# A change to a kernel

A Trainium2 kernel in raw Bass. Each change is traced through the code before it is run; then its result is given, and at the end why.

## The inputs

From the reference program:

~~~python
D_MODEL = 1024
BATCH = 1
SEQ = 1024
DEPTH = 1
MIX_WIDTH = D_MODEL
SB_HEADS = 8
SB_HEAD_DIM = 64
SB_WIDTH = SB_HEADS * SB_HEAD_DIM
SB_SCALE = SB_HEAD_DIM ** -0.5
MLA_HEADS = 4
QK_NOPE = 128
QK_ROPE = 64
V_DIM = 128
Q_LORA = 256
KV_LORA = 128
MLA_WIDTH = MLA_HEADS * V_DIM
MLA_SCALE = (QK_NOPE + QK_ROPE) ** -0.5
ROPE_BASE = 10000.0
IN_COLS = 3 * SB_WIDTH + Q_LORA + KV_LORA + QK_ROPE
D_FF = 4 * D_MODEL
BLOCK_Q = 128
NORM_EPS = 1e-6
_first_inputs = first_inputs
_narrow_inputs = first_inputs
DEPTH_2 = 2
BLOCK = 128
HEAD_DIM = 64
N_HEADS_FOX = 16
N_HEADS_DIL = 16
WIDTH_FOX = N_HEADS_FOX * HEAD_DIM
WIDTH_DIL = N_HEADS_DIL * HEAD_DIM
DIL_PATTERNS = ((128, 1), (512, 4), (2048, 16))
N_HEADS_RET = 4
RET_QK_DIM = 256
RET_V_DIM = 512
RET_CHUNK = 128
ROT_BASE = 10000.0
EPS = 1e-6
NEG = -1e30
N_EVEN = (DEPTH_2 + 1) // 2
N_ODD = DEPTH_2 // 2
EVEN_IN = 4 * WIDTH_FOX + N_HEADS_FOX + 4 * WIDTH_DIL
EVEN_MIX = WIDTH_FOX + WIDTH_DIL
f32 = jnp.float32
def setup_inputs(seed=0):
    out = dict(first_inputs(seed))
    for name, value in second_inputs(seed + 1).items():
        if name != "x":
            out[name + "_2"] = value
    return out
def setup_inputs(seed=0):
    import zlib
    import numpy as np
    out = dict(_drawn_inputs(seed))
    spreads = {}
    factors = {'even_norm_2': 8.0, 'even_b_f_2': 3.947, 'odd_norm_2': 64.0, 'final_norm_2': 7.38}
    for name, (base, spread) in spreads.items():
        noise = np.random.default_rng([zlib.crc32(name.encode()), seed]).standard_normal(out[name].shape)
        drawn = base * np.exp(spread * noise) if base else spread * noise
        out[name] = __import__('jax').numpy.asarray(drawn.astype(out[name].dtype))
    for name, factor in factors.items():
        out[name] = (out[name] * factor).astype(out[name].dtype)
    return out
~~~

## The kernel

This version passes the check below. Parts that the changes do not touch are left out, as marked.

~~~python
from contextlib import ExitStack
import numpy as np
import concourse.bass as bass
from concourse import mybir
ALU = mybir.AluOpType
ACT = mybir.ActivationFunctionType
F32 = mybir.dt.float32
FR = mybir.dt.float32r
BF16 = mybir.dt.bfloat16
I32 = mybir.dt.int32
P = 128
SEQ = 1024
D = 1024
KT = D // P
TT = SEQ // P
HALF = 512
EPS = 1e-6
NEG = -1e30
SB_HEADS, SB_DIM = 8, 64
SB_WIDTH = SB_HEADS * SB_DIM
MLA_HEADS, NOPE, ROPE, V_DIM = 4, 128, 64, 128
Q_LORA, KV_LORA = 256, 128
# ... lines 23 to 30 left out
RET_HEADS, RET_QK, RET_V = 4, 256, 512
# ... lines 32 to 39 left out
        self.sem = sem
        self.base = 0
    def at(self, v):
        return v + self.base
    def close(self, counts):
        self.base += counts
# ... lines 46 to 58 left out
    decay = np.where(late >= 0, gamma[:, None, None] ** np.maximum(late, 0)[None], 0.0) * RET_QK ** -0.5
    rf = np.zeros((P, 2), np.float32)
    i = r % (ROPE // 2)
    rf[:, 0] = (np.float32(10000.0) ** (-(i.astype(np.float32)) / np.float32(ROPE // 2))).astype(np.float32)
    rf[:, 1] = np.where(r % ROPE < ROPE // 2, -1.0, 1.0)
    return dict(causal=causal, dilated=dilated, ret_cos=np.cos(ang).astype(np.float32),
                ret_sin=np.sin(ang).astype(np.float32), decay=decay.astype(np.float32), rope=rf)
def program(nc, x, positions, attn_norm_g, w_in, q_a_norm_g, w_q_b, kv_a_norm_g, w_kv_b, sb_out_norm_g,
            mla_out_norm_g, w_o, mlp_norm_g, w_up, w_down, final_norm_g, even_norm, even_w_in, even_b_f,
            even_w_out, odd_norm, odd_w_in, odd_w_out, final_norm_2, out):
    top = ExitStack()
    def sem(name):
        return Mark(top.enter_context(nc.semaphore(name)))
    def allocator(ctx, stage):
        def sb(name, shape, dt=F32):
            return ctx.enter_context(nc.sbuf_tensor(f"{stage}_{name}", shape, dt))
        return sb
    sb0 = allocator(top, "all")
# ... lines 77 to 82 stand in the diff
    squares_dve = sem("squares_dve")
    mean_sq = sem("mean_sq")
    ln_done = sem("ln_done")
    root = sem("root")
    newton = sem("newton")
    normed = sem("normed")
    turned = sem("turned")
    hi_done = sem("hi_done")
    lo_done = sem("lo_done")
    w_raw = [sem(f"w_raw{i}") for i in range(5)]
    w_go = sem("w_go")
    w_hi = sem("w_hi")
    w_lo = sem("w_lo")
    w_used = sem("w_used")
    dense_done = sem("dense_done")
    dense_out = sem("dense_out")
    added = sem("added")
    doubled = sem("doubled")
# ... lines 101 to 143 left out
    H = nc.dram_tensor("scratch_h", [SEQ, D], F32).ap()
# ... lines 145 to 149 left out
    UH = sb0("u_hi", [P, KT, SEQ], FR)
    UL = sb0("u_lo", [P, KT, SEQ], FR)
    ident = sb0("ident", [P, P])
# ... lines 153 to 155 left out
    x2 = x.rearrange("b s d -> (b s) d")
    out2 = out.rearrange("b s d -> (b s) d")
    flat = lambda g: g.rearrange("a n -> (a n)")
    one = lambda g: g.rearrange("a k n -> (a k) n")
# ... lines 160 to 162 left out
    with nc.Block() as block:
        @block.scalar
        def _(act):
            load_exp_and_ln()
        @block.sync
        def _(sp):
            sp.sem_inc(stored.sem, 16)
        @block.vector
        def _(dve):
            for m in h_out:
                dve.sem_inc(m.sem, 16)
            dve.sem_inc(head_out.sem, 1)
            dve.sem_inc(y_out.sem, 1)
        @block.gpsimd
        def _(pool):
            nc.gpsimd.memset(ident[:], 0.0).then_inc(step_pool.sem, 1)
            nc.gpsimd.memset(mask_causal[:], 0.0).then_inc(step_pool.sem, 1)
            nc.gpsimd.memset(mask_strict[:], 0.0).then_inc(step_pool.sem, 1)
            pool.wait_ge(step_pool.sem, step_pool.at(3))
            nc.gpsimd.affine_select(out=ident[:], in_=ident[:], compare_op=ALU.not_equal, fill=1.0, base=0,
                                    pattern=[[-1, P]], channel_multiplier=1).then_inc(step_pool.sem, 1)
            nc.gpsimd.affine_select(out=mask_causal[:], in_=mask_causal[:], compare_op=ALU.is_ge, fill=NEG,
                                    base=0, pattern=[[-1, P]], channel_multiplier=1)
            nc.gpsimd.affine_select(out=mask_strict[:], in_=mask_strict[:], compare_op=ALU.is_gt, fill=NEG,
                                    base=0, pattern=[[-1, P]], channel_multiplier=1)
            pool.wait_ge(step_pool.sem, step_pool.at(4))
            nc.gpsimd.tensor_copy(ident16[:], ident[:]).then_inc(step_pool.sem, 1)
# ... lines 190 to 197 left out
        nc.scalar.activation(r, ln, ACT.Exp, scale=-0.5).then_inc(root.sem, 1)
# ... lines 199 to 214 left out
    def norm_stage(stage, segments, src=None, resident=None, dest=None, in_place=False, hi=None, lo=None, save=None,
                   ahead=None, opening=True, beside=None):
        ctx = ExitStack()
        sb = allocator(ctx, stage)
        ns = len(segments)
        W = sum(w for _, w, _ in segments)
        groups = [range(k, min(k + 4, W // P)) for k in range(0, W // P, 4)]
        ng = len(groups)
        xt = resident if src is None else sb("x", [P, TT, W])
        turning = hi is not None
        gains = sb("gains", [P, W])
        junk = sb("junk", [P, W])
        xn = sb("xn", [P, 2, W])
        stat = sb("stat", [P, 5, ns, TT])
        ss, v, ln, r, q = (stat[:, i] for i in range(5))
# ... lines 230 to 232 left out
        def place(t, g):
            return (slice(None), slice(groups[g][0], groups[g][-1] + 1), slice(t * P, t * P + P))
        block = nc.Block()
        with block:
            @block.sync
            def _(sp):
                for c0, w, g in segments:
                    sp.dma_start(gains[:, c0:c0 + w], g.partition_broadcast(P)).then_inc(gain_in.sem, 16)
                if src is not None:
                    rows = src.rearrange("(t p) d -> p t d", p=P)
                    for i in range(4):
                        sp.dma_start(xt[:, 2 * i:2 * i + 2, :], rows[:, 2 * i:2 * i + 2, :])\
                            .then_inc(tile_in[i].sem, 16)
                if ahead is not None:
                    w, per, unit = ahead
                    for u in range(w.slots):
                        w_load(sp, w, 0, per, u, unit(0, u))
                if save is not None:
                    sp.dma_start(save.rearrange("(t p) d -> p t d", p=P), xt[:]).then_inc(stored.sem, 16)
                    sp.wait_ge(stored.sem, stored.at(16))
                if dest is not None:
                    to = dest.rearrange("(t p) d -> p t d", p=P)
                    for t in range(TT):
                        sp.wait_ge(normed.sem, normed.at(t + 1))
# ... lines 257 to 260 left out
            def _(pool):
                if ahead is not None:
                    w, per, unit = ahead
                    w_open_pool(pool, w)
                    for u in range(w.slots):
                        w_split(pool, w, 0, per, u, fresh=True)
                if beside is not None:
                    beside(pool)
            @block.scalar
            def _(act):
                for t in range(0, TT, 2):
                    if src is not None:
                        act.wait_ge(tile_in[t // 2].sem, tile_in[t // 2].at(16))
                    if t:
                        act.wait_ge(squares.sem, squares.at(t // 2 * ns))
                    for s, (c0, w, g) in enumerate(segments):
                        nc.scalar.activation(junk[:, c0:c0 + w], xt[:, t, c0:c0 + w], ACT.Square,
                                             accum_out=ss[:, s, t:t + 1]).then_inc(squares.sem, 1)
                rstd_chain_act(act, v, ln, r)
                if turning:
                    for t in range(TT):
                        for g in range(ng):
                            n = ng * t + g
                            act.wait_ge(turned.sem, turned.at(n + 1))
                            nc.scalar.activation(hi[place(t, g)], banks(n), ACT.Copy).then_inc(hi_done.sem, 1)
            @block.vector
            def _(dve):
                for t in range(1, TT, 2):
                    if src is not None:
                        dve.wait_ge(tile_in[t // 2].sem, tile_in[t // 2].at(16))
                    if t > 1:
                        dve.wait_ge(squares_dve.sem, squares_dve.at(t // 2 * ns))
                    for s, (c0, w, g) in enumerate(segments):
                        nc.vector.tensor_tensor_reduce(out=xn[:, 0, c0:c0 + w], in0=xt[:, t, c0:c0 + w],
                                                       in1=xt[:, t, c0:c0 + w], scale=1.0, scalar=0.0, op0=ALU.mult,
                                                       op1=ALU.add, accum_out=ss[:, s, t:t + 1])\
                            .then_inc(squares_dve.sem, 1)
                dve.wait_ge(squares.sem, squares.at(TT // 2 * ns))
                dve.wait_ge(squares_dve.sem, squares_dve.at(TT // 2 * ns))
                for s, (c0, w, g) in enumerate(segments):
                    last = nc.vector.tensor_scalar(v[:, s, :], ss[:, s, :], 1.0 / w, EPS, ALU.mult, ALU.add)
                last.then_inc(mean_sq.sem, 1)
                rstd_chain_dve(dve, v, r, q)
                dve.wait_ge(gain_in.sem, gain_in.at(16 * ns))
                def scale(t):
                    if dest is not None and t >= 2:
                        dve.wait_ge(h_out[t % 2].sem, h_out[t % 2].at(16 * (t // 2 + 1)))
                    for s, (c0, w, g) in enumerate(segments):
                        last = nc.vector.scalar_tensor_tensor(
                            out=xt[:, t, c0:c0 + w] if in_place else xn[:, t % 2, c0:c0 + w], in0=xt[:, t, c0:c0 + w],
                            scalar=r[:, s, t:t + 1], in1=gains[:, c0:c0 + w],
                            op0=ALU.mult, op1=ALU.mult)
                    last.then_inc(normed.sem, 1)
                if src is not None:
                    for i in range(4):
                        dve.wait_ge(tile_in[i].sem, tile_in[i].at(16))
                scale(0)
                scale(1)
                for t in range(TT):
                    if turning:
                        for g in range(ng):
                            n = ng * t + g
                            dve.wait_ge(hi_done.sem, hi_done.at(n + 1))
                            nc.vector.tensor_tensor(lo[place(t, g)], banks(n), hi[place(t, g)].bitcast(F32),
                                                    ALU.subtract).then_inc(lo_done.sem, 1)
                    if t + 2 < TT:
                        scale(t + 2)
            @block.tensor
            def _(pe):
                if ahead is not None:
                    w_open_pe(pe, ahead[0], opening)
                if turning:
                    for t in range(TT):
                        pe.wait_ge(normed.sem, normed.at(t + 1))
                        for g in range(ng):
                            n = ng * t + g
                            if n >= 4:
                                pe.wait_ge(lo_done.sem, lo_done.at(n - 3))
                            for c, k in enumerate(groups[g]):
                                last = nc.tensor.transpose(ps[:, n % 4, c * P:c * P + P],
                                                           xn[:, t % 2, k * P:k * P + P], ident[:])
                            last.then_inc(turned.sem, 1)
        gain_in.close(16 * ns)
        if src is not None:
            for m in tile_in:
                m.close(16)
        if save is not None:
            stored.close(16)
        squares.close(TT // 2 * ns)
        squares_dve.close(TT // 2 * ns)
        rstd_close()
        normed.close(TT)
        if turning:
            turned.close(ng * TT)
            hi_done.close(ng * TT)
            lo_done.close(ng * TT)
# ... lines 357 to 362 stand in the diff
            self.parts = parts
        def __getitem__(self, at):
            rows, s, columns = at
            return self.parts[s][rows, columns]
    class Weights:
        def __init__(self, sb, slots, base=None):
            old = base.slots if base else 0
            self.slots = slots
            raw = sb("w_raw", [P, slots - old, SEQ])
            hi = sb("w_hi", [P, slots - old, SEQ], FR)
            lo = sb("w_lo", [P, slots - old, SEQ], FR)
            self.raw, self.hi, self.lo = (Slots((parts.parts if base else []) + [t[:, s, :] for s in range(slots - old)])
                                          for parts, t in zip((base.raw, base.hi, base.lo) if base else (0, 0, 0),
                                                              (raw, hi, lo)))
    def w_load(sp, w, it, per, u, parts):
        sp.wait_ge(w_lo.sem, w_lo.at(it * per + u + 1))
        for dst, src in parts(w.raw[:, u % w.slots, :]):
            sp.dma_start(dst, src).then_inc(w_raw[u % w.slots].sem, 16)
    def w_open_pool(pool, w):
        pool.sem_inc(w_lo.sem, w.slots)
    def w_open_pe(pe, w, opening=True):
        pe.sem_inc(w_used.sem, w.slots - (1 if opening else 0))
    def w_split(pool, w, it, per, u, loads=1, fresh=False):
        s = u % w.slots
        uses = per // w.slots
        pool.wait_ge(w_raw[s].sem, w_raw[s].at((it * uses + u // w.slots + 1) * 16 * loads))
        if not fresh:
            pool.wait_ge(w_used.sem, w_used.at(it * per + u + 1))
        pool.sem_inc(w_go.sem, 1)
        nc.gpsimd.tensor_copy(w.hi[:, s, :], w.raw[:, s, :]).then_inc(w_hi.sem, 1)
        pool.wait_ge(w_hi.sem, w_hi.at(it * per + u + 1))
        nc.gpsimd.tensor_tensor(w.lo[:, s, :], w.raw[:, s, :], w.hi[:, s, :].bitcast(F32),
                                ALU.subtract).then_inc(w_lo.sem, 1)
    def w_arrived(pe, w, it, per, u):
        pe.wait_ge(w_lo.sem, w_lo.at(it * per + u + 1 + w.slots))
    def w_close(w, rounds, per, opening=True):
        w_lo.close(rounds * per + w.slots)
        w_used.close(rounds * per + w.slots - (1 if opening else 0))
# ... lines 401 to 403 left out
    def w_load_all(sp, w, rounds, per, unit, ahead):
        if not ahead:
            with sp.Fori(0, rounds) as it:
                for u in range(per):
                    w_load(sp, w, it, per, u, unit(it, u))
# ... lines 409 to 427 left out
    def product(dst, lhs, rhs, first, last, opens=False):
# ... lines 429 to 447 left out
    def pair_unit(weight, bases):
        return lambda it, u: cols(weight, it * P + bases[u])
    def out_unit(weight):
        rows = weight.rearrange("(k p) n -> p k n", p=P)
        return lambda it, u: lambda raw: [(raw.rearrange("p (k c) -> p k c", c=HALF),
                                           rows[:, 2 * u:2 * u + 2, bass.ds(it * HALF, HALF)])]
    def mlp_unit(up, down):
        drows = down.rearrange("(k p) n -> p k n", p=P)
        n = HALF // P
        def unit(it, u):
            if u < n:
                return cols(up, it * HALF + u * P)
            half, pair = divmod(u - n, 2)
            return lambda raw: [(raw.rearrange("p (k c) -> p k c", c=HALF),
                                 drows[:, bass.ds(it * n + 2 * pair, 2), half * HALF:(half + 1) * HALF])]
        return unit
    def ret_unit(weight):
        rows = weight.rearrange("(k p) n -> p k n", p=P)
        qk_w, v_w = RET_HEADS * RET_QK, RET_HEADS * RET_V
        def unit(it, u):
            if u < 4:
                a, base = u % 2, qk_w * (u // 2)
                return lambda raw: [(raw.rearrange("p (k c) -> p k c", c=RET_QK),
                                     rows[:, 4 * a:4 * a + 4, bass.ds(it * RET_QK + base, RET_QK)])]
            return cols(weight, it * RET_V + (2 * qk_w + (u - 4) * P if u < 8 else 2 * qk_w + v_w + (u - 8) * P))
        return unit
    def stick_stage(stage, rounds, weight, bases, w):
        ctx = ExitStack()
        sb = allocator(ctx, stage)
        per = 3
        ND = 2 * per
        KN, QN, VN = (sb(name, [P, SEQ]) for name in ("k_next", "q_next", "v_next"))
        NEXT = (KN, QN, VN)
        QHL, KHH, KLO = (sb(name, [P, 2, SEQ], FR) for name in ("q_hi_lo", "k_hi_hi", "k_lo"))
        V = sb("v", [P, 2, TT, P])
# ... lines 483 to 535 left out
        block = nc.Block()
        with block:
            @block.sync
            def _(sp):
                for p in range(1, rounds):
                    for u in range(per):
                        w_load(sp, w, p, per, u, cols(weight, p * P + bases[u]))
# ... lines 543 to 677 left out
            def _(act):
                def take_half(p, n, src):
# ... lines 680 to 688 left out
                    nc.scalar.activation(NEXT[u][:, half * HALF:(half + 1) * HALF], src, ACT.Copy,
                                         scale=SB_DIM ** -0.5 if u == 1 else 1.0).then_inc(dense_out.sem, 1)
# ... lines 691 to 842 left out
    def even_stage(stage, kinds, rounds, weight, bases, b_f, w, after):
        ctx = ExitStack()
        sb = allocator(ctx, stage)
        per = 4
        total = rounds * len(kinds)
        starts = [i * rounds for i in range(len(kinds))]
        QN, KN, VN, GN = (sb(name, [P, SEQ]) for name in ("q_next", "k_next", "v_next", "g_next"))
        NEXT = (QN, KN, VN, GN)
        QHL, KHH, KLO = (sb(name, [P, 2, SEQ], FR) for name in ("q_hi_lo", "k_hi_hi", "k_lo"))
        GT, GE = sb("gT", [P, SEQ]), sb("ge", [P, SEQ])
        NS = 16
        GROUPS = 4
# ... lines 855 to 869 left out
        stat = sb("stat", [P, 4, NS])
# ... lines 871 to 915 left out
        block = nc.Block()
        with block:
            @block.sync
            def _(sp):
                for dst, src in cols(weight, 4 * WIDTH)(f_raw):
                    sp.dma_start(dst, src).then_inc(w_raw[4].sem, 16)
                sp.dma_start(fb[:], b_f).then_inc(table_in.sem, 16)
                for u in range(w.slots, per):
                    w_load(sp, w, 0, per, u, cols(weight, bases[0][u]))
                for i, (start, cs) in enumerate(zip(starts, bases)):
                    with sp.Fori(0 if i else 1, rounds) as it:
                        for u in range(per):
                            w_load(sp, w, it + start if start else it, per, u, cols(weight, it * P + cs[u]))
                sp.wait_ge(w_lo.sem, w_lo.at(total * per + w.slots))
                for u in range(w.slots):
                    for dst, src in after(0, u)(w.raw[:, u, :]):
                        sp.dma_start(dst, src).then_inc(w_raw[u].sem, 16)
# ... lines 933 to 1005 left out
            def _(pe):
# ... lines 1007 to 1107 left out
                def forget():
                    pe.wait_ge(forget_w.sem, forget_w.at(2))
                    hi, lo = (f.rearrange("p b c -> p (b c)") for f in (f_hi, f_lo))
# ... lines 1111 to 1133 left out
            def _(act):
                act.dma_start(dilated[:], tables["dilated"]).then_inc(gain_in.sem, 16)
                def take_half(pair, n, bank):
                    u, half = n // 2, n % 2
                    act.wait_ge(dense_done.sem, dense_done.at(ND * pair + n + 1))
                    nc.scalar.activation(NEXT[u][:, half * HALF:(half + 1) * HALF], ps[:, bank, :], ACT.Copy,
                                         scale=SB_DIM ** -0.5 if u == 0 else 1.0).then_inc(dense_out.sem, 1)
# ... lines 1141 to 1150 left out
                def split_of(pair, hh, i):
                    src, dst = ((QN, QHL), (KN, KHH), (KN, KHH))[i]
                    out_rows = main(1 - hh) if i == 2 else main(hh)
                    nc.scalar.activation(dst[out_rows, hh, :], src[main(hh), :], ACT.Copy).then_inc(split_hi.sem, 1)
                def v_hi(pair, g, bank):
# ... lines 1156 to 1158 left out
                    rows = bank.rearrange("p (t c) -> p t c", c=P)
# ... lines 1160 to 1283 left out
            def _(dve):
# ... lines 1285 to 1303 left out
                def v_lo(pair, g, bank):
                    dve.wait_ge(v_out_act.sem, v_out_act.at(2 * pair + g + 1))
                    rows = bank.rearrange("p (t c) -> p t c", c=P)
# ... lines 1307 to 1436 left out
    def low_stage(stage, weight, C, KR, RC, RS, kept, load_after):
        ctx = ExitStack()
        sb = allocator(ctx, stage)
        w = Weights(sb, 5, kept)
        c0 = 3 * SB_WIDTH
# ... lines 1442 to 1460 left out
        block = nc.Block()
        with block:
            @block.sync
            def _(sp):
                sp.dma_start(pos[:], positions.rearrange("b s -> (b s)").partition_broadcast(P))\
                    .then_inc(step_pos.sem, 16)
                sp.dma_start(rf[:], tables["rope"]).then_inc(step_pos.sem, 16)
                for u in range(5):
                    w_load(sp, w, 0, 5, u, units[u])
                load_after(sp)
                sp.wait_ge(table_in.sem, table_in.at(32))
            @block.gpsimd
            def _(pool):
                w_open_pool(pool, w)
                for u in range(5):
                    w_split(pool, w, 0, 5, u, loads[u])
# ... lines 1477 to 1495 left out
            def _(act):
                act.wait_ge(step_dve.sem, step_dve.at(9))
                nc.scalar.activation(RS[:], A[:], ACT.Sin).then_inc(step_act.sem, 1)
                act.wait_ge(step_dve.sem, step_dve.at(18))
                nc.scalar.activation(RC[:], B[:], ACT.Sin).then_inc(step_act.sem, 1)
                for n in range(6):
                    u, half = n // 2, n % 2
                    act.wait_ge(dense_done.sem, dense_done.at(n + 1))
                    nc.scalar.activation(CT[:, u, half * HALF:half * HALF + HALF], ps[:, n % 6, :], ACT.Copy)\
                        .then_inc(dense_out.sem, 1)
                for t in range(TT):
                    act.wait_ge(turned.sem, turned.at(t + 1))
                    nc.scalar.activation(C[:, t, :], ps[:, 6 + t % 2, 0:3 * P], ACT.Copy).then_inc(hi_done.sem, 1)
                load_exp_and_ln()
# ... lines 1510 to 1568 left out
    def latent_weights(raw, WH, WL, XH, XL):
# ... lines 1570 to 1575 left out
        def split(pool):
# ... lines 1577 to 1579 left out
            for i, (W_, X_) in enumerate(((WH, XH), (WL, XL))):
                pool.wait_ge(step_pool.sem, step_pool.at(1 + i))
                for it in range(2):
                    for k in range(2):
                        v = W_[:, k * QW:(k + 1) * QW].rearrange("p (h c) -> p h c", c=NOPE + ROPE)
                        src = v[:, 2 * it:2 * it + 2, NOPE:NOPE + ROPE]
# ... lines 1586 to 1621 left out
        block = nc.Block()
# ... lines 1623 to 1699 left out
    def latent_stage(stage, QN, KN, QRP, KRH, KRL, V, rows, x, g_sb):
        ctx = ExitStack()
        sb = allocator(ctx, stage)
# ... lines 1703 to 1706 left out
        stat = sb("stat", [P, 4, MLA_HEADS * TT])
        top_, nb, tot, inv = (stat[:, i, :] for i in range(4))
        W = SB_WIDTH
        gains = sb("gains", [P, W])
        junk, xn = sb("junk", [P, W]), sb("xn", [P, 2, W])
        sums = sb("sums", [P, 5, TT])
        ss, v, ln, r, q = (sums[:, i, :] for i in range(5))
# ... lines 1714 to 1752 left out
        block = nc.Block()
        with block:
            @block.sync
            def _(sp):
                sp.dma_start(bias[:], tables["causal"]).then_inc(table_in.sem, 16)
                sp.dma_start(gains[:], g_sb.partition_broadcast(P)).then_inc(gain_in.sem, 16)
                of = OM.rearrange("(t p) d -> p t d", p=P)
                for i in range(4):
                    sp.dma_start(x[:, 2 * i:2 * i + 2, :], of[:, 2 * i:2 * i + 2, 0:W]).then_inc(tile_in[i].sem, 16)
# ... lines 1762 to 1866 left out
            def _(dve):
                def bounded(long, c):
# ... lines 1869 to 1873 left out
                    nc.vector.tensor_tensor_reduce(
                        out=probs_of(long, c), in0=scores_of(long)[:, 0:n], in1=bias[:, (TT - 1 - qt) * P:SEQ],
                        scale=1.0, scalar=-3e38, op0=ALU.add, op1=ALU.max, accum_out=top_[:, s])\
# ... lines 1877 to 1901 left out
                def scale(t):
# ... lines 1903 to 1906 left out
                def lo_of(t):
                    dve.wait_ge(hi_done.sem, hi_done.at(t + 1))
                    at = (slice(None), slice(0, W // P), slice(t * P, t * P + P))
                    nc.vector.tensor_tensor(UL[at], TURN.rearrange("p (k c) -> p k c", c=P), UH[at].bitcast(F32),
                                            ALU.subtract).then_inc(lo_done.sem, 1)
# ... lines 1912 to 1960 left out
    def out_stage(stage, ktiles, weight, residual, X, from_dram, w, ahead):
        ctx = ExitStack()
        sb = allocator(ctx, stage)
        per = ktiles // 2
# ... lines 1965 to 1971 left out
        block = nc.Block()
        with block:
            @block.sync
            def _(sp):
                w_load_all(sp, w, 2, per, out_unit(weight), ahead)
            @block.gpsimd
            def _(pool):
                w_split_all(pool, w, 2, per, ahead)
# ... lines 1980 to 2016 left out
            def _(dve):
                dve.sem_inc(added.sem, TT)
                if from_dram:
                    for k in range(ktiles):
                        dve.wait_ge(hi_done.sem, hi_done.at(k + 1))
                        nc.vector.tensor_tensor(y(k)[1], yraw[:, k % 2, :], y(k)[0].bitcast(F32), ALU.subtract)\
                            .then_inc(lo_done.sem, 1)
                with dve.Fori(0, 2) as it:
                    for t in range(TT):
                        dve.wait_ge(dense_done.sem, dense_done.at(TT * it + t + 1))
                        dve.wait_ge(tile_in[t // 2].sem, tile_in[t // 2].at(16))
                        x_at = X[:, t, bass.ds(it * HALF, HALF)]
                        nc.vector.tensor_tensor(x_at, ps[:, t, :], x_at, ALU.add).then_inc(added.sem, 1)
# ... lines 2030 to 2040 left out
    def mlp_stage(stage, up, down, h, w):
        ctx = ExitStack()
        sb = allocator(ctx, stage)
        GT_ = 4
        rounds = D_FF // (GT_ * P)
        per = 2 * GT_
        XH = sb("hid_hi", [P, GT_, SEQ], FR)
        XL = sb("hid_lo", [P, GT_, SEQ], FR)
        A = sb("relu", [P, 2, HALF])
        B = sb("square", [P, 2, HALF])
        block = nc.Block()
        with block:
            @block.sync
            def _(sp):
                w_load_all(sp, w, rounds, per, mlp_unit(up, down), True)
            @block.gpsimd
            def _(pool):
                w_split_all(pool, w, rounds, per, True)
# ... lines 2059 to 2089 left out
            def _(act):
                with act.Fori(0, rounds) as it:
                    for n in range(8):
                        act.wait_ge(dense_done.sem, dense_done.at(8 * it + n + 1))
                        nc.scalar.activation(A[:, n % 2, :], ps[:, n % 4, :], ACT.Relu).then_inc(relu_done.sem, 1)
                        act.wait_ge(relu_done.sem, relu_done.at(8 * it + n + 1))
                        if n >= 2:
                            act.wait_ge(lo_done.sem, lo_done.at(8 * it + n - 1))
                        nc.scalar.activation(B[:, n % 2, :], A[:, n % 2, :], ACT.Square).then_inc(square_done.sem, 1)
# ... lines 2099 to 2122 left out
    def retention_stage(stage, weight, w):
        ctx = ExitStack()
        sb = allocator(ctx, stage)
        per = 12
# ... lines 2127 to 2133 left out
        V = sb("v", [P, TT, RET_V])
# ... lines 2135 to 2141 left out
        stat = sb("stat", [P, TT, 12])
        S = [ps[:, 0:2, :].rearrange("p b c -> p (b c)"), ps[:, 2:4, :].rearrange("p b c -> p (b c)")]
        block = nc.Block()
        with block:
            @block.sync
            def _(sp):
                sp.dma_start(COS[:], tables["ret_cos"]).then_inc(gain_in.sem, 16)
                sp.dma_start(SIN[:], tables["ret_sin"]).then_inc(gain_in.sem, 16)
                w_load_all(sp, w, RET_HEADS, per, ret_unit(weight), True)
            @block.gpsimd
            def _(pool):
                w_split_all(pool, w, RET_HEADS, per, True)
# ... lines 2154 to 2242 left out
            def _(act):
                with act.Fori(0, RET_HEADS) as it:
# ... lines 2245 to 2277 left out
                    act.dma_start(YT[bass.ds(it * NV, NV), :, :].rearrange("a p t -> p a t"), yT[:])\
                        .then_inc(stored.sem, 16)
                act.wait_ge(stored.sem, stored.at(16 * RET_HEADS))
            @block.vector
            def _(dve):
                dve.wait_ge(gain_in.sem, gain_in.at(32))
                with dve.Fori(0, RET_HEADS) as it:
                    for i, dst in enumerate((Q, K)):
                        for half in range(2):
# ... lines 2287 to 2294 left out
                            nc.vector.tensor_tensor(tmp[:, 0, :], odd, SIN[:, at], ALU.mult).then_inc(rot_step.sem, 1)
                            nc.vector.tensor_tensor(dst[:, 1, at], even, SIN[:, at], ALU.mult)\
                                .then_inc(rot_step.sem, 1)
                            nc.vector.tensor_tensor(tmp[:, 1, :], odd, COS[:, at], ALU.mult).then_inc(rot_step.sem, 1)
# ... lines 2299 to 2310 left out
                    def gate(j):
                        c = NV * it + j
                        dve.wait_ge(gate_exp.sem, gate_exp.at(4 * c + 3))
                        nc.vector.scalar_tensor_tensor(out=GE[:], in0=GT[:, j, :], scalar=0.0, in1=GE[:], op0=ALU.min,
                                                       op1=ALU.subtract).then_inc(gate_step.sem, 1)
# ... lines 2316 to 2324 left out
                    dve.wait_ge(table_in.sem, table_in.at(16 * it + 16))
# ... lines 2326 to 2330 left out
                    def gated_out(i):
                        at = slice(i * P, i * P + P)
                        dve.wait_ge(y_turned.sem, y_turned.at(TT * it + i + 1))
                        nc.vector.tensor_tensor(yT[:, :, at], ps[:, 4 + i % 2, :].rearrange("p (v c) -> p v c", c=P),
                                                GT[:, :, at], ALU.mult).then_inc(y_out.sem, 1)
# ... lines 2336 to 2338 left out
                    dve.wait_ge(stored.sem, stored.at(16 * it))
                    for i in range(TT):
# ... lines 2341 to 2349 left out
                        nc.vector.tensor_scalar(st[:, 8:9], st[:, 7:8], EPS, None, ALU.add).then_inc(stats_done.sem, 1)
# ... lines 2351 to 2353 left out
                        dve.wait_ge(root.sem, root.at(c + 1))
                        nc.vector.tensor_tensor(q, r, r, ALU.mult).then_inc(newton.sem, 1)
                        dve.wait_ge(newton.sem, newton.at(4 * c + 1))
                        nc.vector.tensor_tensor(q, q, v, ALU.mult).then_inc(newton.sem, 1)
                        dve.wait_ge(newton.sem, newton.at(4 * c + 2))
                        nc.vector.tensor_scalar(q, q, -0.5, 1.5, ALU.mult, ALU.add).then_inc(newton.sem, 1)
                        dve.wait_ge(newton.sem, newton.at(4 * c + 3))
                        nc.vector.tensor_tensor(r, r, q, ALU.mult).then_inc(newton.sem, 1)
                        dve.wait_ge(newton.sem, newton.at(4 * c + 4))
                        if i >= 2:
                            dve.wait_ge(y_turned.sem, y_turned.at(TT * it + i - 1))
                        nc.vector.tensor_scalar(YN[:, i % 2, :], o, st[:, 6:7], r, ALU.subtract, ALU.mult)\
                            .then_inc(normed.sem, 1)
# ... lines 2367 to 2371 left out
        gain_in.close(32)
        table_in.close(16 * R_)
        dense_done.close(24 * R_)
        dense_out.close(16 * R_)
        rot_step.close(24 * R_)
        v_turned.close(8 * R_)
        v_out_dve.close(8 * R_)
        gate_exp.close(4 * NV * R_)
        gate_step.close(2 * NV * R_)
        for m in (scores_ready, decayed, pv_done, ln_done, root, normed, y_turned, y_out):
            m.close(TT * R_)
        stats_done.close(3 * TT * R_)
        newton.close(4 * TT * R_)
        stored.close(16 * R_)
        ctx.close()
    def weights_for(stage, slots, base=None):
        ctx = ExitStack()
        return ctx, Weights(allocator(ctx, stage), slots, base)
# ... lines 2390 to 2396 stand in the diff
    kept, w = weights_for("kept", 2)
    residual = ExitStack()
    X = residual.enter_context(nc.sbuf_tensor("residual_1", [P, TT, D], F32))
    C = X[:, 0:3, :].rearrange("p a b -> p (a b)").rearrange("p (t c) -> p t c", t=TT)
    RC, RS, QR, TR = (X[:, i, :] for i in range(3, 7))
    raw = X[:, 5:8, :].rearrange("p a b -> p (a b)")[:, 0:LATENT_COLS]
    WH, WL = (U[:, 0:3, :].rearrange("p a b -> p (a b)")[:, 0:LATENT_COLS] for U in (UH, UL))
    XH, XL = (U[:, 3, :].rearrange("p (i j k c) -> p i j k c", i=2, j=2, k=2) for U in (UH, UL))
    QRP = UH[:, KT // 2:, :]
    KRH, KRL = UL[:, 4, :], UL[:, 5, :]
    mla = ExitStack()
    sbm = allocator(mla, "latent0")
    KR = sbm("k_rope", [P, SEQ])
    load_raw, split_raw = latent_weights(raw, WH, WL, XH, XL)
    low_stage("low", one(w_in), C, KR, RC, RS, w, load_raw)
    QN = sbm("qn", [P, MLA_HEADS, SEQ])
# ... lines 2413 to 2441 stand in the diff
        out_stage("wr", 2 * PAIRS, one(odd_w_out), H, X, True, w, False)
        norm_stage("nz", [(0, D, final_norm_2)], resident=X, dest=out2)
    kept.close()
    top.close()
_INS = ["x", "positions", "attn_norm_g", "w_in", "q_a_norm_g", "w_q_b", "kv_a_norm_g", "w_kv_b", "sb_out_norm_g",
        "mla_out_norm_g", "w_o", "mlp_norm_g", "w_up", "w_down", "final_norm_g", "even_norm_2", "even_w_in_2",
        "even_b_f_2", "even_w_out_2", "odd_norm_2", "odd_w_in_2", "odd_w_out_2", "final_norm_2"]
def kernel(**inputs):
    import numpy as _np
    import concourse.bacc as _bacc
    from concourse import mybir as _mybir
    from concourse.bass_utils import run_bass_kernel_spmd as _run
    nc = _bacc.Bacc("TRN2", target_bir_lowering=False, num_devices=1)
    arrays, args = {}, []
    for name in _INS:
        a = _np.ascontiguousarray(inputs[name])
        arrays[f"in_{name}_dram"] = a
        args.append(nc.dram_tensor(f"in_{name}_dram", a.shape, _mybir.dt.from_np(a.dtype), kind="ExternalInput").ap())
    args.append(nc.dram_tensor("out_0_dram", (1, SEQ, D), F32, kind="ExternalOutput").ap())
# ... lines 2461 to 2463 left out
~~~

## The check

Each version is built for the chip and then run in the instruction-level simulator with its race detector on. The run must end, and the outputs must be finite and agree with the reference within bounds. A version can fail by a data race, a semaphore race, a deadlock, NaN or inf, wrong values, a read of memory that it has not written, or a refusal by the build. The simulator fills memory that was never written with NaN and refuses most reads of bytes that still belong to an earlier tile. The race detector takes semaphore waits and drains, with what follows from them, as order. Queue order serves between TensorE's matmuls and transposes, except in the row-tile case below; on another engine it does not order a compute instruction's write after an earlier compute instruction's read, whatever the distance. It also counts as data races, when nothing orders them, two engines on one PSUM bank and 32-partition quadrant, reads included; two matmuls from different row tiles of one tiling mode into one bank and quadrant; and two Pool instructions in which different Q7 cores both read or both write the same 16 partitions, the cores being counted from each operand's start partition. A wait on an engine's compute instruction covers its earlier compute instructions. Most reads of SBUF or PSUM bytes last written under another tensor's name are refused, padding included.

## Change 1, to the kernel above

~~~diff
--- before.py
+++ after.py
@@ -77,6 +77,9 @@
     ps = top.enter_context(nc.psum_tensor("ps", [P, 8, HALF], F32))
     tile_in = [sem(f"tile_in{i}") for i in range(4)]
     gain_in = sem("gain_in")
+    gain_turned = sem("gain_turned")
+    gain_out = sem("gain_out")
+    rescaled = sem("rescaled")
     table_in = sem("table_in")
     stored = sem("stored")
     squares = sem("squares")
@@ -357,6 +360,234 @@
         if dest is not None:
             for m in h_out:
                 m.close(16 * (TT // 2))
+        ctx.close()
+    def turn_norm_stage(stage, segments, hi, lo, src=None, resident=None, save=None, ahead=None, opening=True,
+                        beside=None, diagonal=None, pre=None):
+        ctx = ExitStack()
+        sb = allocator(ctx, stage)
+        ns = len(segments)
+        W = sum(w for _, w, _ in segments)
+        NK = W // P
+        GROUPS = (range(0, TT // 2), range(TT // 2, TT))
+        GT_ = TT // 2
+        xt = resident if src is None else sb("x", [P, TT, W])
+        gain_rows = sb("gain_rows", [NK, P])
+        gains = sb("gains", [P, NK])
+        junk = sb("junk", [P, W])
+        junk_dve = sb("junk_dve", [P, W])
+        phases = 1 if pre is None else 2
+        stat = sb("stat", [P, 2 * phases, 5, ns, GT_])
+        scaled = sb("scaled", [P, TT, ns, P]) if diagonal is None else diagonal
+        pre_gains = None if pre is None else sb("pre_gains", [P, W])
+        LAST = 2 * (phases - 1)
+        def group_stat(j):
+            return (stat[:, j, i] for i in range(5))
+        def segment_of(k):
+            return next(s for s, (c0, w, g) in enumerate(segments) if c0 <= k * P < c0 + w)
+        def bank(n):
+            return ps[:, n % 8, :]
+        def place(n):
+            g, k = divmod(n, NK)
+            return (slice(None), k, slice(g * HALF, g * HALF + HALF))
+        block = nc.Block()
+        with block:
+            @block.sync
+            def _(sp):
+                for c0, w, g in segments:
+                    sp.dma_start(gain_rows[c0 // P:(c0 + w) // P, :], g.rearrange("(k p) -> k p", p=P))\
+                        .then_inc(gain_in.sem, 16)
+                if pre is not None:
+                    sp.dma_start(pre_gains[:], pre.partition_broadcast(P)).then_inc(table_in.sem, 16)
+                if src is not None:
+                    rows = src.rearrange("(t p) d -> p t d", p=P)
+                    for i in range(4):
+                        sp.dma_start(xt[:, 2 * i:2 * i + 2, :], rows[:, 2 * i:2 * i + 2, :])\
+                            .then_inc(tile_in[i].sem, 16)
+                if ahead is not None:
+                    w, per, unit = ahead
+                    for u in range(w.slots):
+                        w_load(sp, w, 0, per, u, unit(0, u))
+                if save is not None:
+                    if pre is not None:
+                        sp.wait_ge(rescaled.sem, rescaled.at(TT))
+                    sp.dma_start(save.rearrange("(t p) d -> p t d", p=P), xt[:]).then_inc(stored.sem, 16)
+                    sp.wait_ge(stored.sem, stored.at(16))
+            @block.gpsimd
+            def _(pool):
+                if ahead is not None:
+                    w, per, unit = ahead
+                    w_open_pool(pool, w)
+                    pool.wait_ge(mean_sq.sem, mean_sq.at(LAST + 2))
+                    for u in range(w.slots):
+                        w_split(pool, w, 0, per, u, fresh=True)
+                if beside is not None:
+                    beside(pool)
+            @block.scalar
+            def _(act):
+                def squared(g):
+                    ss, v, ln, r, q = group_stat(g)
+                    for i in (0, 2):
+                        t = GROUPS[g][i]
+                        if src is not None:
+                            act.wait_ge(tile_in[t // 2].sem, tile_in[t // 2].at(16))
+                        if t:
+                            act.wait_ge(squares.sem, squares.at(t // 2 * ns))
+                        for s, (c0, w, _) in enumerate(segments):
+                            nc.scalar.activation(junk[:, c0:c0 + w], xt[:, t, c0:c0 + w], ACT.Square,
+                                                 accum_out=ss[:, s, i:i + 1]).then_inc(squares.sem, 1)
+                def chain(j):
+                    ss, v, ln, r, q = group_stat(j)
+                    act.wait_ge(mean_sq.sem, mean_sq.at(j + 1))
+                    nc.scalar.activation(ln, v, ACT.Ln).then_inc(ln_done.sem, 1)
+                    act.wait_ge(ln_done.sem, ln_done.at(j + 1))
+                    nc.scalar.activation(r, ln, ACT.Exp, scale=-0.5).then_inc(root.sem, 1)
+                def squared_again(t):
+                    ss, v, ln, r, q = group_stat(2 + t // GT_)
+                    act.wait_ge(rescaled.sem, rescaled.at(t + 1))
+                    act.wait_ge(squares.sem, squares.at(TT // 2 * ns + t))
+                    nc.scalar.activation(junk[:], xt[:, t, :], ACT.Square, accum_out=ss[:, 0, t % GT_:t % GT_ + 1])\
+                        .then_inc(squares.sem, 1)
+                squared(0)
+                chain(0)
+                act.wait_ge(gain_turned.sem, gain_turned.at(1))
+                nc.scalar.activation(gains[:], bank(7)[:, 0:NK], ACT.Copy).then_inc(gain_out.sem, 1)
+                squared(1)
+                act.wait_ge(gain_out.sem, gain_out.at(1))
+                if pre is not None:
+                    chain(1)
+                    for t in range(GT_):
+                        squared_again(t)
+                    chain(2)
+                    squared_again(4)
+                    squared_again(5)
+                for n in range(2 * NK):
+                    if n == 1:
+                        if pre is not None:
+                            squared_again(6)
+                            squared_again(7)
+                        chain(LAST + 1)
+                    act.wait_ge(turned.sem, turned.at(n + 1))
+                    nc.scalar.activation(hi[place(n)], bank(n), ACT.Copy, scale=gains[:, n % NK:n % NK + 1])\
+                        .then_inc(hi_done.sem, 1)
+            @block.vector
+            def _(dve):
+                def squared(g):
+                    ss, v, ln, r, q = group_stat(g)
+                    for i in (1, 3):
+                        t = GROUPS[g][i]
+                        if src is not None:
+                            dve.wait_ge(tile_in[t // 2].sem, tile_in[t // 2].at(16))
+                        if t > 1:
+                            dve.wait_ge(squares_dve.sem, squares_dve.at(t // 2 * ns))
+                        for s, (c0, w, _) in enumerate(segments):
+                            nc.vector.tensor_tensor_reduce(out=junk_dve[:, c0:c0 + w], in0=xt[:, t, c0:c0 + w],
+                                                           in1=xt[:, t, c0:c0 + w], scale=1.0, scalar=0.0,
+                                                           op0=ALU.mult, op1=ALU.add, accum_out=ss[:, s, i:i + 1])\
+                                .then_inc(squares_dve.sem, 1)
+                    dve.wait_ge(squares.sem, squares.at((g + 1) * 2 * ns))
+                    dve.wait_ge(squares_dve.sem, squares_dve.at((g + 1) * 2 * ns))
+                    mean(g)
+                def mean(j):
+                    ss, v, ln, r, q = group_stat(j)
+                    for s, (c0, w, _) in enumerate(segments):
+                        last = nc.vector.tensor_scalar(v[:, s, :], ss[:, s, :], 1.0 / w, EPS, ALU.mult, ALU.add)
+                    last.then_inc(mean_sq.sem, 1)
+                def mean_again(g):
+                    dve.wait_ge(squares.sem, squares.at(TT // 2 * ns + (g + 1) * GT_))
+                    mean(2 + g)
+                def chain(j):
+                    ss, v, ln, r, q = group_stat(j)
+                    dve.wait_ge(root.sem, root.at(j + 1))
+                    dve.wait_ge(mean_sq.sem, mean_sq.at(j + 1))
+                    nc.vector.tensor_tensor(q, r, r, ALU.mult).then_inc(newton.sem, 1)
+                    dve.wait_ge(newton.sem, newton.at(4 * j + 1))
+                    nc.vector.tensor_tensor(q, q, v, ALU.mult).then_inc(newton.sem, 1)
+                    dve.wait_ge(newton.sem, newton.at(4 * j + 2))
+                    nc.vector.tensor_scalar(q, q, -0.5, 1.5, ALU.mult, ALU.add).then_inc(newton.sem, 1)
+                    dve.wait_ge(newton.sem, newton.at(4 * j + 3))
+                    nc.vector.tensor_tensor(r, r, q, ALU.mult).then_inc(newton.sem, 1)
+                    dve.wait_ge(newton.sem, newton.at(4 * j + 4))
+                def diagonals(g):
+                    ss, v, ln, r, q = group_stat(LAST + g)
+                    for i, t in enumerate(GROUPS[g]):
+                        for s in range(ns):
+                            last = nc.vector.tensor_scalar(scaled[:, t, s, :], ident[:], r[:, s, i:i + 1], None,
+                                                           ALU.mult)
+                        last.then_inc(normed.sem, 1)
+                def rescale(t):
+                    ss, v, ln, r, q = group_stat(t // GT_)
+                    nc.vector.scalar_tensor_tensor(out=xt[:, t, :], in0=xt[:, t, :],
+                                                   scalar=r[:, 0, t % GT_:t % GT_ + 1], in1=pre_gains[:],
+                                                   op0=ALU.mult, op1=ALU.mult).then_inc(rescaled.sem, 1)
+                def lo_of(n):
+                    k = n % NK
+                    dve.wait_ge(hi_done.sem, hi_done.at(n + 1))
+                    nc.vector.scalar_tensor_tensor(out=lo[place(n)], in0=bank(n), scalar=gains[:, k:k + 1],
+                                                   in1=hi[place(n)].bitcast(F32), op0=ALU.mult, op1=ALU.subtract)\
+                        .then_inc(lo_done.sem, 1)
+                squared(0)
+                chain(0)
+                if pre is None:
+                    diagonals(0)
+                squared(1)
+                if pre is not None:
+                    dve.wait_ge(table_in.sem, table_in.at(16))
+                    for t in range(4):
+                        rescale(t)
+                    chain(1)
+                    rescale(4)
+                    mean_again(0)
+                    rescale(5)
+                    chain(2)
+                    diagonals(0)
+                    rescale(6)
+                    rescale(7)
+                dve.wait_ge(gain_out.sem, gain_out.at(1))
+                for n in range(2 * NK):
+                    if pre is not None and n == 2:
+                        mean_again(1)
+                    if n == min(3, NK - 1):
+                        chain(LAST + 1)
+                        diagonals(1)
+                    lo_of(n)
+            @block.tensor
+            def _(pe):
+                if ahead is not None:
+                    w_open_pe(pe, ahead[0], opening)
+                pe.wait_ge(gain_in.sem, gain_in.at(16 * ns))
+                nc.tensor.transpose(bank(7)[:, 0:NK], gain_rows[:], ident[0:NK, 0:NK]).then_inc(gain_turned.sem, 1)
+                pe.wait_ge(gain_out.sem, gain_out.at(1))
+                for n in range(2 * NK):
+                    g, k = divmod(n, NK)
+                    if n >= 8:
+                        pe.wait_ge(lo_done.sem, lo_done.at(n - 7))
+                    for i, t in enumerate(GROUPS[g]):
+                        if k == 0:
+                            if src is not None:
+                                pe.wait_ge(tile_in[t // 2].sem, tile_in[t // 2].at(16))
+                            pe.wait_ge(normed.sem, normed.at(t + 1))
+                        last = nc.tensor.matmul(bank(n)[:, i * P:i * P + P], xt[:, t, k * P:k * P + P],
+                                                scaled[:, t, segment_of(k), :], start=True, stop=True)
+                    last.then_inc(turned.sem, 1)
+        gain_in.close(16 * ns)
+        gain_turned.close(1)
+        gain_out.close(1)
+        if src is not None:
+            for m in tile_in:
+                m.close(16)
+        if save is not None:
+            stored.close(16)
+        squares.close(TT // 2 * ns + (TT if pre is not None else 0))
+        squares_dve.close(TT // 2 * ns)
+        if pre is not None:
+            table_in.close(16)
+            rescaled.close(TT)
+        for m in (mean_sq, ln_done, root):
+            m.close(2 * phases)
+        newton.close(8 * phases)
+        normed.close(TT)
+        for m in (turned, hi_done, lo_done):
+            m.close(2 * NK)
         ctx.close()
     class Slots:
         def __init__(self, parts):
@@ -2390,7 +2621,7 @@
     bases = [SB_WIDTH, 0, 2 * SB_WIDTH]
     even_bases = [[i * WIDTH for i in range(4)], [DIL_BASE + i * WIDTH for i in range(4)]]
     held, w = weights_for("sb", 3)
-    norm_stage("n1", [(0, D, flat(attn_norm_g))], src=x2, hi=UH, lo=UL, ahead=(w, 3, pair_unit(one(w_in), bases)),
+    turn_norm_stage("n1", [(0, D, flat(attn_norm_g))], src=x2, hi=UH, lo=UL, ahead=(w, 3, pair_unit(one(w_in), bases)),
                opening=False)
     stick_stage("sb", SB_HEADS // 2, one(w_in), bases, w)
     held.close()
@@ -2413,29 +2644,29 @@
     KN = sbm("kn", [P, MLA_HEADS, SEQ])
     V = sbm("v", [P, TT, MLA_HEADS * V_DIM])
     with nc.sbuf_tensor("c_hi", [P, 3, SEQ], FR) as CH, nc.sbuf_tensor("c_lo", [P, 3, SEQ], FR) as CL:
-        norm_stage("nc", [(0, Q_LORA, flat(q_a_norm_g)), (Q_LORA, KV_LORA, flat(kv_a_norm_g))], resident=C,
-                   hi=CH, lo=CL, beside=split_raw)
+        turn_norm_stage("nc", [(0, Q_LORA, flat(q_a_norm_g)), (Q_LORA, KV_LORA, flat(kv_a_norm_g))], resident=C,
+                   hi=CH, lo=CL, beside=split_raw,
+                        diagonal=V[:, :, 0:2 * P].rearrange("p t (s c) -> p t s c", c=P))
         step_pool.close(2)
         heads_stage("heads", CH, CL, WH, WL, XH, XL, KR, RC, RS, QR, TR[:, 0:HALF], QN, KN, QRP, KRH, KRL, V)
     latent_stage("mla", QN, KN, QRP, KRH, KRL, V, X[:, :, SB_WIDTH:], X[:, :, 0:SB_WIDTH], flat(sb_out_norm_g))
     mla.close()
     with residual:
-        norm_stage("no", [(0, SB_WIDTH, flat(mla_out_norm_g))], resident=X[:, :, SB_WIDTH:],
+        turn_norm_stage("no", [(0, SB_WIDTH, flat(mla_out_norm_g))], resident=X[:, :, SB_WIDTH:],
                    hi=UH[:, KT // 2:, :], lo=UL[:, KT // 2:, :], ahead=(w, KT // 2, out_unit(one(w_o))))
         out_stage("wo", KT, one(w_o), x2, X, False, w, True)
         held, w4 = weights_for("mlp", 4, w)
-        norm_stage("nm", [(0, D, flat(mlp_norm_g))], resident=X, hi=UH, lo=UL,
+        turn_norm_stage("nm", [(0, D, flat(mlp_norm_g))], resident=X, hi=UH, lo=UL,
                    ahead=(w4, 8, mlp_unit(one(w_up), one(w_down))))
         mlp_stage("mlp", one(w_up), one(w_down), X, w4)
         held.close()
-        norm_stage("nf", [(0, D, final_norm_g)], resident=X, in_place=True)
-        norm_stage("ne", [(0, D, flat(even_norm))], resident=X, hi=UH, lo=UL, save=H,
+        turn_norm_stage("ne", [(0, D, flat(even_norm))], resident=X, hi=UH, lo=UL, save=H, pre=final_norm_g,
                    ahead=(w, 4, pair_unit(one(even_w_in), even_bases[0])), opening=False)
     even_stage("even", ["fox", "dil"], PAIRS, one(even_w_in), even_bases, even_b_f.rearrange("a n -> n a"), w,
                out_unit(one(even_w_out)))
     with nc.sbuf_tensor("residual_2", [P, TT, D], F32) as X:
         out_stage("we", 2 * PAIRS, one(even_w_out), H, X, True, w, True)
-        norm_stage("nr", [(0, D, flat(odd_norm))], resident=X, hi=UH, lo=UL, save=H,
+        turn_norm_stage("nr", [(0, D, flat(odd_norm))], resident=X, hi=UH, lo=UL, save=H,
                    ahead=(w, 12, ret_unit(one(odd_w_in))))
     retention_stage("ret", one(odd_w_in), w)
     with nc.sbuf_tensor("residual_3", [P, TT, D], F32) as X:
~~~

### Trace

Step 1. The hunks in order.
- Hunk 1 adds three semaphores: gain_turned, gain_out, rescaled.
- Hunk 2 adds `turn_norm_stage`. It uses gain_rows [NK,P], gains [P,NK], junk, junk_dve, stat, scaled (or `diagonal`), pre_gains, PSUM banks n % 8, and the squares, mean_sq, root, newton, normed, turned, hi_done, lo_done and rescaled counts.
- Hunk 3 makes n1 use it (NK=8, ns=1, src=x2).
- Hunk 4 makes nc use it (NK=3, ns=2, diagonal in V), then no (NK=4) and nm (NK=8). It removes nf and gives ne `pre=final_norm_g`, and it moves nr.

Step 2. Is there space, and are the operands legal? The old turning stage held gains, junk and xn, 16 KiB at W=1024. The new one holds junk 4, junk_dve 4 and scaled 4 KiB, plus pre_gains 4 KiB in ne only. The rest is small: gain_rows 512 bytes, gains 32, stat 320 in ne. Growth is under 1 KiB in ne and negative in n1. The matmul takes xt and scaled, both F32 in SBUF, and writes 4 × 128 columns into one bank, which is 512 fp32. The lo instruction has one PSUM input, `in0=bank(n)`, with its other tensor in SBUF, inside the limit of one PSUM tensor input that the Trainium skill's PSUM page gives. No refusal shows.

Step 3. Does `start=True` on all four matmuls of a bank lose data? The PSUM page says first_mm clears bits and not data. The four outputs are disjoint columns and nothing accumulates afterwards, so the earlier values stay. With scaled = ident·r, the product xt.T @ diag gives x[t,k]·r[t] transposed, and the gain becomes a per-partition scale. The values are as intended.

Step 4. Gains. PE waits `gain_in.at(16 * ns)`, the full sum of every gain DMA, and transposes [NK,128] into bank 7. ACT waits gain_turned 1 and copies out. PE waits gain_out 1 before n=0, so bank 7 is free long before n=7. ACT waits gain_out 1 before using gains as a scale, and DVE waits it before lo_of(0). These accesses are ordered.

Step 5. Bank reuse. At n=8 PE waits lo_done 1, at n=15 it waits lo_done 8. lo_of(n) waits hi_done n+1, so ACT's read and DVE's read of one bank are ordered. The next PE write follows both, so no PSUM collision appears.

Step 6. The path without pre, n1. DVE runs squared(0): t=1, t=3 (wait squares_dve 1), then squares 2, squares_dve 2, and mean(0) gives mean_sq 1. ACT runs t=0, t=2 and then chain(0), giving root 1. DVE chain(0) takes newton to 4 and diagonals(0) gives normed 4. squared(1) covers t=5, 7 against ACT's t=4, 6, and mean(1) gives mean_sq 2. ACT issues hi 0, then at n==1 chain(1) waits mean_sq 2, which DVE issues before its loop. DVE's chain(1) at n==3 finds root 2, and PE n=8 finds normed 5..8. For nc, min(3, 2)=2 puts diagonals(1) before lo_of(2), and PE n=3 finds normed 5. These stages finish. Pool's wait on mean_sq 2 is also met, and `w_open_pool` comes before that wait, so SP's loads proceed.

Step 7. V as the diagonal in nc: V[:, :, 0:256] is written by DVE under V's own name before PE reads it, and the heads stage follows the block. No unwritten bytes are read.

Step 8. ne, the start of the pre path. The first squares of t=4..7 must finish before an in-place rescale. DVE's squared(1) waits squares 4 and squares_dve 4 before rescale(0), so those reads are done. rescale(0..3) gives rescaled 4. ACT has run chain(1) (root 2) and squared_again(0..3), each waiting squares 4+t, which reaches squares 8. DVE chain(1) and rescale(4) give rescaled 5; mean_again(0) waits squares 8 and gives mean_sq 3. rescale(5) follows. ACT chain(2) waits mean_sq 3 and gives root 3, then squared_again(4), (5) reach squares 10. DVE chain(2), diagonals(0), rescale(6), (7) give normed 4 and rescaled 8. All of this is met.

Step 9. ne, the loop. Who supplies the fourth mean_sq increment? Here LAST=2. PE n=0 gives turned 1. ACT at n=0 waits turned 1 and issues hi 0, hi_done 1. DVE n=0 runs lo_of(0), lo_done 1.
- ACT at n=1: squared_again(6), squared_again(7), squares 12; then `chain(LAST + 1)` = chain(3), whose first line is `act.wait_ge(mean_sq.sem, mean_sq.at(j + 1))`, so mean_sq 4. Hi 1 stands after this call.
- DVE at n=1: the condition `n == 2` is false, so lo_of(1) runs `dve.wait_ge(hi_done.sem, hi_done.at(n + 1))`, so hi_done 2.
- mean_sq 4 comes only from mean_again(1), which DVE reaches at n==2, after lo_of(1).
- hi_done 2 comes only from ACT's hi 1, after chain(3).

Step 10. Can anything else break the circle? The mean_sq increments in this stage are mean(0), mean(1), mean(2) and mean(3), one each. No other engine increments mean_sq or hi_done here. The bases do not help, since `m.close(2 * phases)` and `m.close(2 * NK)` match the earlier stages' increments: 2 and 2·NK without pre. Each engine's sequencer stands at its wait in program order. ACT waits for DVE and DVE waits for ACT. PE stops at n=8 for lo_done 1 or later at the missing normed 5, and Pool waits mean_sq 4 as well. This happens on every schedule.

Step 11. Remaining places. The save in ne waits rescaled 8, reached in step 8, so it does not race with rescale. nr runs without pre and would behave as n1. Nothing earlier than ne shows a race: xt reads by PE are behind normed, and r and q are behind the newton waits.

Step 12. Weighing. The one fault found is certain: in the ne stage ACT waits for mean_sq 4 before hi 1 while DVE waits for hi_done 2 before the mean that supplies it. The preceding stages trace clean, so the forecast is that the run stops there in a deadlock.

Verdict before the run: it deadlocks (chance of passing: 2 in 100).

### Result

The version deadlocked.

~~~text
DeadlockException: Deadlock detected!
simulate(): machine quiescent with 55 timeline(s) still parked — deadlock:
  core 0 I-11003: parked on SemWait { wait: SyncWait { sync_type: semaphore, id: 112, ant_name: Some("mean_sq"), wait_mode: sem_ge_imm, wait_value: Some(13), wait_reg: None }, receive_overhead_ns: 8 }
  core 0 I-11063: parked on SemWait { wait: SyncWait { sync_type: semaphore, id: 112, ant_name: Some("mean_sq"), wait_mode: sem_ge_imm, wait_value: Some(13), wait_reg: None }, receive_overhead_ns: 8 }
  core 0 I-11160: parked on SemWait { wait: SyncWait { sync_type: semaphore, id: 118, ant_name: Some("hi_done"), wait_mode: sem_ge_imm, wait_value: Some(128), wait_reg: None }, receive_overhead_ns: 7 }
[cut]
~~~

## Trying a fix

Step 9 found this circle. The two waits for `mean_sq` 13 fit `chain(LAST + 1)` on ACT and Pool's `LAST + 2`; `hi_done` 128 fits `lo_of(1)`. The message is cut. `mean_again(1)` has to precede `lo_of(1)`; moving it keeps ACT's order.

~~~diff
--- before.py
+++ after.py
@@ -545,5 +545,5 @@
                 dve.wait_ge(gain_out.sem, gain_out.at(1))
                 for n in range(2 * NK):
-                    if pre is not None and n == 2:
+                    if pre is not None and n == 1:
                         mean_again(1)
                     if n == min(3, NK - 1):
~~~

At n = 1 the Vector engine now waits for squares 12, which ACT reaches after hi 0 and rescaled 8 without needing any later Vector work. `mean_again(1)` then supplies mean_sq 4, so `chain(3)`, hi 1 and Pool proceed; `chain(3)` on the Vector engine still follows at n = 3. No count or space total changes. The remaining risk is a fault later in ne or in nr that the deadlock hid; none shows in the printed lines. Chance of passing: 90 in 100.

The patched version passed the check.

The run confirms that `mean_again(1)` ahead of `lo_of(1)` cures the deadlock in the simulator; the patched version was not run on a chip. The patch adds no order that ACT's code did not already require: `lo_of(1)` had to follow the same mean anyway. Changing ACT's `if n == 1:` to `n == 2` would be another place to mend, not tried. The owners that the try gives to the waits rest on bases in part left out.

## Why change 1 failed

The deciding rule comes from the code: the increment that each wait still needs, the stage's fourth of mean_sq and second of hi_done, stands behind the other engine's wait. Before the change, `norm_stage` issued its one mean_sq increment ahead of the hi and lo loops. The Trainium skill's overview gives each engine its own instruction stream, synchronized only by semaphores, and its page on debugging hangs names unsatisfiable waits as a cause. A chip would therefore hang too; not run.

The trace in hindsight. The forecast was right. Steps 9 and 10 decided it, with the exact pair of waits.

Step 10 is false in the first of its two alternatives, where it says "PE stops at n=8 for lo_done 1 or later at the missing normed 5". The stage's lo_done 1 is supplied by `lo_of(0)`, as step 9 itself says, so PE passes that wait and stops within n = 8 at normed 5.

The trace named no second fault. The patched version's pass settles, for the simulator, the questions of space, bank reuse and the in-place rescale. Step 7's "No unwritten bytes are read" rested, as far as it covers the heads stage, on left-out lines.

To carry over. When two engines run matching loops with extra work inserted at chosen trips, check for each inserted wait that its producer stands, on the other engine, before any wait that needs, directly or through other engines, the first engine's later output. Do so separately for the optional path, here `pre`, with the stage's real counts.
